# A change to a kernel

A Trainium2 kernel in Tile. Each change is traced through the code before it is run; then its result is given, and at the end why.

## The inputs

From the reference program:

~~~python
D_MODEL = 1024
BATCH = 1
SEQ = 1024
DEPTH = 2
N_A_LAYERS = DEPTH // 2
N_B_LAYERS = DEPTH - N_A_LAYERS
S5_GROUP = 16
S5_GROUPS = D_MODEL // S5_GROUP
S5_STATE = 64
DT_MIN = 0.001
DT_MAX = 0.1
SB_HEADS = 16
SB_HEAD_DIM = D_MODEL // SB_HEADS
Q_BLOCK = 128
D_FF = 4 * D_MODEL
DEEPNORM_ALPHA = (2.0 * DEPTH) ** 0.25
DEEPNORM_BETA = (8.0 * DEPTH) ** -0.25
LN_EPS = 1e-5
kernel_name = "s5_stickbreaking_yoco_deepnorm"
~~~

The reference program's inputs, by name, type and shape:

~~~text
x: float32 [1, 1024, 1024]
s5_w_in: float32 [1, 1024, 1024]
s5_lambda_re: float32 [1, 64, 64]
s5_lambda_im: float32 [1, 64, 64]
s5_b_re: float32 [1, 64, 64, 16]
s5_b_im: float32 [1, 64, 64, 16]
s5_c_re: float32 [1, 64, 16, 64]
s5_c_im: float32 [1, 64, 16, 64]
s5_d: float32 [1, 1024]
s5_log_step: float32 [1, 64]
s5_w_glu: float32 [1, 1024, 1024]
s5_b_glu: float32 [1, 1024]
s5_w_out: float32 [1, 1024, 1024]
sb_w_kv: float32 [1024, 2048]
sb_w_q: float32 [1, 1024, 1024]
sb_w_out: float32 [1, 1024, 1024]
mlp_w1: float32 [2, 1024, 4096]
mlp_b1: float32 [2, 4096]
mlp_w2: float32 [2, 4096, 1024]
mlp_b2: float32 [2, 1024]
ln_mix_g: float32 [2, 1024]
ln_mix_b: float32 [2, 1024]
ln_mlp_g: float32 [2, 1024]
ln_mlp_b: float32 [2, 1024]
~~~

## The kernel

This version passes the check below. Parts that the changes do not touch are left out, as marked.

~~~python
import math
from contextlib import ExitStack
import concourse.bass as bass
import concourse.tile as tile
from concourse import mybir
from concourse.masks import make_identity
from concourse._compat import with_exitstack
F32 = mybir.dt.float32
F32R = mybir.dt.float32r
AF = mybir.ActivationFunctionType
ALU = mybir.AluOpType
PSUM = bass.MemoryType.PSUM
DRAM = bass.MemoryType.DRAM
P = 128
D = 1024
S = 1024
KD = D // P
FF = 4096
NG = 64
NST = 64
GH = 16
T8 = 8
NC = S // T8
HEADS = 16
HD = 64
HF = 512
ALPHA = 4.0 ** 0.25
EPS = 1e-5
LAG = 2
NP = FF // P // 2
CH = 4
TWO_PI = 2.0 * math.pi
# ... lines 33 to 35 left out
MAGIC = 1.5 * 2.0 ** 23
PI_IN = 3.1415925
GELU_C = math.sqrt(2.0 / math.pi)
GELU_A = 0.044715
@with_exitstack
def trunk(ctx, tc, A, out):
    nc = tc.nc
    act, dve, pool, pe, dma = nc.scalar, nc.vector, nc.gpsimd, nc.tensor, nc.sync
    cst = ctx.enter_context(tc.tile_pool(name="cst", bufs=1))
    drp = ctx.enter_context(tc.tile_pool(name="drp", bufs=1, space=DRAM))
    acts = ctx.enter_context(ExitStack())
    actp = acts.enter_context(tc.tile_pool(name="actp", bufs=4))
    def mkpool(st, name, bufs, space=None, side=None):
        kw = {"space": space} if space is not None else {}
        if side:
            kw["side"] = side
        return st.enter_context(tc.tile_pool(name=name, bufs=bufs, reuse_waits="tile", **kw))
    ident = cst.tile([P, P], F32, name="ident")
    make_identity(nc, ident)
    ones = cst.tile([P, 1], F32, name="ones")
    dve.memset(ones, 1.0)
    warm = cst.tile([P, 1], F32, name="warm")
    act.copy(warm, ones)
    nhalf = cst.tile([P, 1], F32, name="nhalf")
    dve.memset(nhalf, -0.5)
    bglu = cst.tile([P, KD], F32, name="bglu")
    b1s = [cst.tile([P, FF // P], F32, name=f"b1_{l}") for l in range(2)]
    def load_biases():
        dma.dma_start(bglu, A["b_glu"])
        for l in range(2):
            dma.dma_start(b1s[l], A["b1"][l])
    x2_d = drp.tile([S, D], F32, name="x2_d")
    x_d = [drp.tile([S, D], F32, name=f"xm{l}_d") for l in range(2)]
    h_d = drp.tile([NP, 7, P, HF], F32, name="h_d")
    v_d = drp.tile([HEADS, KD, P, P], F32R, name="v_d")
    o_d = drp.tile([2, D, S], F32, name="o_d")
    class Act:
        def __init__(self, pl, tag, name):
            self.t = [pl.tile([P, KD // 2, S], F32R, tag=tag, name=f"{name}{q}") for q in range(2)]
        def __getitem__(self, i):
            k = i[1]
            q = (k.start if isinstance(k, slice) else k) // 4
            k = slice(k.start - 4 * q, k.stop - 4 * q) if isinstance(k, slice) else k - 4 * q
            return self.t[q][(i[0], k) + tuple(i[2:])]
    def act_tiles(pl, tag, name):
        return [Act(pl, tag, f"{name}_{x}") for x in "hl"]
    def half(h):
        return slice(h * HF, (h + 1) * HF)
    def tok(t):
        return slice(t * P, (t + 1) * P)
    def dense_fm(ps, w, xa, ks=range(KD), hs=(0, 1)):
        for k in ks:
            wh, wl = w[k]
            for h in hs:
                pe.matmul(ps[h], wh, xa[0][:, k, half(h)], start=(k == 0), stop=False)
            for h in hs:
                pe.matmul(ps[h], wh, xa[1][:, k, half(h)], start=False, stop=False)
            for h in hs:
                pe.matmul(ps[h], wl, xa[0][:, k, half(h)], start=False, stop=(k == KD - 1))
    def dense_tm(ps, xa, t, ws, ks=range(KD)):
        for k in ks:
            wh, wl = ws[k]
            pe.matmul(ps, xa[0][:, k, tok(t)], wh, start=(k == 0), stop=False)
            pe.matmul(ps, xa[0][:, k, tok(t)], wl, start=False, stop=False)
            pe.matmul(ps, xa[1][:, k, tok(t)], wh, start=False, stop=(k == KD - 1))
    def split(hi, lo, src):
        act.copy(hi, src)
        dve.tensor_sub(lo, src, hi)
    def load_w(pl, src, name, cols=D, raw=None, tag="w"):
        out = []
        for c in range(cols // HF):
            t = pl.tile([P, 2, HF], F32R, tag=tag, name=f"w_{name}{c}")
            r = raw
            if r is None:
                r = raws[-1].tile([P, HF], F32, tag="raw", name=f"r_{name}{c}")
                dma.dma_start(r, src[:, c] if len(src.shape) == 3 else src[:, half(c)])
            split(t[:, 0], t[:, 1], r)
            out.append((t[:, 0], t[:, 1]))
        return out
    raws = []
    class Slots:
        def __init__(self, pools):
            self.pools, self.n = pools, 0
        def load(self, src, name):
            return load_w(self.next(), src, name)
        def next(self):
            self.n += 1
            return self.pools[(self.n - 1) % len(self.pools)]
        def of(self, src, name):
            return load_w(self.next(), None, name, HF, src)[0]
    def rows2(w, j, cols):
        return w[2 * j * P:2 * (j + 1) * P, cols].rearrange("(a p) f -> p a f", p=P)
    def flat(ws):
        return sum(ws, [])
    def by_k(w):
        return [tuple(v[:, tok(q)] for v in c) for c in w for q in range(HF // P)]
    def bcast(pl, src, name, tag=None):
        t = pl.tile([P, D], F32, tag=tag or name, name=name)
        dma.dma_start(t, src.to_broadcast([P, D]))
        return t
    class LayerNorm:
        def __init__(self, pl, y, g, b, nm, last=False, dst=None, gp=None, late=False):
            self.pl, self.y, self.g, self.b, self.nm, self.last, self.dst = pl, y, g, b, nm, last, dst
            self.gp, self.late = gp, late
            self.st = pl.tile([P, 2, 6], F32, tag="bnst", name=f"st{nm}", bufs=8)
        def stats(self, *hs):
            for h in hs or (0, 1):
                dve.bn_stats(self.st[:, h], self.y[:, half(h)])
        def center(self):
            pl, y, nm = self.pl, self.y, self.nm
            mv = pl.tile([P, 2], F32, tag="bnmv", name=f"mv{nm}", bufs=4)
            dve.bn_aggr(mv, self.st)
            ve = pl.tile([P, 2], F32, tag="bnve", name=f"ve{nm}", bufs=4)
            dve.tensor_scalar(ve[:, 0:1], mv[:, 1:2], EPS, None, op0=ALU.add)
            dve.tensor_scalar(ve[:, 1:2], mv[:, 0:1], -1.0, None, op0=ALU.mult)
            self.rs = pl.tile([P, 1], F32, tag="bnrs", name=f"rs{nm}", bufs=4)
            pool.tensor_tensor(self.rs, ve[:, 0:1], nhalf, op=ALU.pow)
            for c in self.parts():
                act.activation(y[:, c], y[:, c], AF.Identity, bias=ve[:, 1:2])
        def parts(self):
            return [half(0), half(1)] if self.last else [slice(0, D)]
        def scale(self):
            y = self.y
            for h in range(2) if self.gp else ():
                c = half(h)
                dve.scalar_tensor_tensor(y[:, c], y[:, c], self.rs, self.gp[h], op0=ALU.mult, op1=ALU.mult)
                if self.late:
                    dve.tensor_add(y[:, c], y[:, c], self.b[:, c])
                    dma.dma_start(self.dst[:, c], y[:, c])
            if self.gp and not self.late:
                pool.tensor_add(y, y, self.b)
                dma.dma_start(self.dst, y)
# ... lines 168 to 172 left out
    def transpose(psp, tag, y, kq, nm):
        pt = psp.tile([P, 4, P], F32, tag=tag, name=f"pt{nm}")
        for k in range(4):
            pe.transpose(pt[:, k], y[:, tok(kq * 4 + k)], ident)
        return pt
    def transpose_split(psp, tag, y, t, xa, nm):
        for kq in range(2):
            pt = transpose(psp, tag, y, kq, f"{nm}_{t}{kq}")
            ks = slice(kq * 4, kq * 4 + 4)
            split(xa[0][:, ks, tok(t)], xa[1][:, ks, tok(t)], pt)
    class XOps:
        def __init__(self, pl, nm):
            self.nm, self.t2 = nm, {}
            self.op = {n_: self.two(pl, "act", n_) for n_ in ("B11", "B21", "B22")}
            self.ring = pl.tile([P, 2, 4, HF], F32, tag="act", name=f"{nm}ring")
        def two(self, pl, tag, n_):
            t = pl.tile([P, 2, KD // 2, HF], F32R, tag=tag, name=f"{self.nm}{n_}")
            return t[:, 0], t[:, 1]
        def put(self, psp, tag, n_, src, t):
            pt = psp.tile([P, 4, P], F32, tag=tag, name=f"pt{self.nm}{n_}{t}")
            for k in range(4):
                pe.transpose(pt[:, k], src[:, tok(k)], ident)
            h_, l_ = [v[:, :, tok(t % 4)] for v in self.op[n_]]
            split(h_, l_, pt)
        def first(self, psp, tag, y, t):
            for n_, h in (("B11", 0), ("B21", 1)):
                self.put(psp, tag, n_, y[t][:, half(h)], t)
        def more(self, tp_, tag):
            for n_ in ("T1", "T2", "T3", "T4"):
                self.op[n_] = self.two(tp_, tag, n_)
        def sums(self, y, t):
            a0, a1, b0, b1 = [y[t - 4 * j][:, half(h)] for j in (1, 0) for h in range(2)]
            dve.tensor_sub(a0, a0, b0)
            t2 = self.t2[t] = raws[-1].tile([P, HF], F32, tag="raw", name=f"{self.nm}t2{t}")
            dve.tensor_add(t2, a0, b1)
            dve.tensor_sub(b0, b1, b0)
            dve.tensor_sub(a1, t2, a1)
        def second(self, psp, tag, y, t):
            self.put(psp, tag, "B22", y[t][:, half(1)], t)
        def third(self, psp, tag, y, t):
            self.put(psp, tag, "T1", y[t - 4][:, half(0)], t)
            self.put(psp, tag, "T2", self.t2.pop(t), t)
            self.put(psp, tag, "T3", y[t][:, half(0)], t)
            self.put(psp, tag, "T4", y[t - 4][:, half(1)], t)
    gT = None
    glu, wbs = ExitStack(), ExitStack()
    with ExitStack() as ph:
        sp = mkpool(ph, "s5f", 1)
        up_ = mkpool(ph, "s5u", 2)
        rs_ = ExitStack()
        wp = mkpool(rs_, "s5w", 8, side="right")
        prs = ExitStack()
        pr = mkpool(prs, "s5p", 1, side="right")
        NQ = 32
        def small(nm, shape=(P, NQ)):
            return pr.tile(list(shape), F32, tag=nm, name=nm)
        lr, li, ls = small("lr"), small("li"), small("ls")
        x_in = {}
        def load_x(k, h):
            x_in[k, h] = xp.tile([P, HF], F32, tag="xraw", name=f"xr{k}{h}")
            dma.dma_start(x_in[k, h], A["xT"][tok(k), half(h)])
# ... lines 234 to 237 left out
        raw0 = raws[-1].tile([P, HF], F32, tag="raw", name="r_win000")
# ... lines 239 to 243 left out
        di = [sp.tile([P, 4, 32], F32, name=f"di{x}") for x in range(2)]
        dsk = sp.tile([32, NG], F32, name="dsk")
        Dm = [sp.tile([P, 4, P], F32, name=f"Dm{x}") for x in range(2)]
        Mt = sp.tile([P, 4, NC], F32, name="Mt")
        pool.memset(Mt, 0.0)
        VTs = [sp.tile([P, 4, T8 + 1, GH], F32, name=f"VT{x}") for x in range(2)]
# ... lines 250 to 277 left out
        NS = 8
# ... lines 279 to 299 left out
        def cmul(o, a, b, n):
            u, w = t1[:, :n], t2[:, :n]
            dve.tensor_mul(u, a[0], b[0])
            dve.tensor_mul(w, a[1], b[1])
            dve.tensor_sub(o[0], u, w)
            dve.tensor_mul(u, a[0], b[1])
            dve.tensor_mul(w, a[1], b[0])
            dve.tensor_add(o[1], u, w)
        def bcn(x, n):
            return [v.unsqueeze(1).to_broadcast([P, n, NQ]) for v in x]
# ... lines 310 to 338 left out
        X1 = sp.tile([P, 8, 2, NQ], F32, name="X1")
        X2 = sp.tile([P, 8, 2, NQ], F32, name="X2")
        Q1 = sp.tile([P, 9, 2, NQ], F32, name="Q1")
        Q2 = sp.tile([P, 9, 2, NQ], F32, name="Q2")
        M8 = sp.tile([P, 2, NQ], F32, name="M8")
# ... lines 344 to 347 left out
        TA = [sp.tile([P, NQ, 8], F32, name=f"TA{x}") for x in range(2)]
        TB = [sp.tile([P, NQ, 16], F32, name=f"TB{x}") for x in range(2)]
# ... lines 350 to 358 left out
        u_sb = [up_.tile([P, 32, T8, GH], F32, tag="u", name=f"u{n}") for n in range(2)]
        def load_w_in(n, k, raw=None):
            return load_w(wp, A["w_in"][tok(k), half(n)], f"win{n}{k}", HF, raw)[0]
        def u_mm(ps, w, k, j):
            pe.matmul(ps, xT[0][:, k, tok(j)], w[0], start=(k == 0), stop=False)
            pe.matmul(ps, xT[0][:, k, tok(j)], w[1], start=False, stop=False)
            pe.matmul(ps, xT[1][:, k, tok(j)], w[0], start=False, stop=(k == KD - 1))
        pbs = {}
        def load_bc(n):
            if n not in pbs:
                pbs[n] = sp.tile([P, 4, 4, GH], F32, tag="pb", name=f"pb{n}", bufs=2)
                dma.dma_start(pbs[n], A["s5bc"][n])
        def u_out(n, j, ps):
            act.copy(u_sb[n][:, :, j], ps.rearrange("p (g h) -> p g h", h=GH))
        with ExitStack() as ph2:
            psa = mkpool(ph2, "psa", 8, PSUM)
            ps = [psa.tile([P, HF], F32, tag="u", name=f"pa{j}") for j in range(T8)]
# ... lines 376 to 397 left out
        psu = mkpool(glu, "psu", 2, PSUM)
        ps1 = mkpool(glu, "ps1", 2, PSUM)
        def tmp(name, sh):
            t = tp.tile([P, 4 * 9 * GH], F32, tag="tmp", name=name, bufs=1)[:, :sh[1] * sh[2] * sh[3]]
            return t.rearrange("p (a b c) -> p a b c", a=sh[1], b=sh[2])
        def outer_tables(i):
# ... lines 404 to 407 left out
            cc = tp.tile(sh, F32, tag="cc", name=f"cc{i}", bufs=1)
            sc = tp.tile(sh, F32, tag="sc", name=f"sc{i}", bufs=1)
# ... lines 410 to 419 left out
            for hh in range(2):
                r = slice(hh * 64, hh * 64 + 64)
                pair = []
                for tag, src in (("C", cc), ("S", sc)):
                    t_ = tp.tile([P, 4, NC], F32, tag=tag, name=f"{tag}{i}{hh}", bufs=2)
# ... lines 425 to 429 left out
        class Half:
            def __init__(self, n):
                self.n, self.i, self.hh = n, n // 2, n % 2
                self.nm = f"_{n}"
                self.qs = slice(self.i * 4, self.i * 4 + 4)
                self.g0 = 4 * n
            def t(self, tag, shape=(P, 4, NC), bufs=1):
                return tp.tile(list(shape), F32, tag=tag, name=f"{tag}{self.nm}", bufs=bufs)
            def coef(self, tabs, m):
                sh = [P, 4, m, GH]
                return [v[:, 0:m, self.hh, self.qs].rearrange("p m q -> p q m") for v in tabs], sh
            def product(self, out, x, c, sh):
                t = tmp(f"t{c}{self.nm}", sh)
                x = [v.unsqueeze(3).to_broadcast(sh) for v in x]
                b = [pbs[self.n][:, c + y].unsqueeze(2).to_broadcast(sh) for y in range(2)]
                dve.tensor_mul(out, x[0], b[0])
                dve.tensor_mul(t, x[1], b[1])
                dve.tensor_add(out, out, t)
            def v_coef(self):
                self.VT = VTs[self.hh]
                xx, sh = self.coef((X1, X2), T8)
                self.product(self.VT[:, :, 0:T8], [v[:, :, ::-1] for v in xx], 0, sh)
            def v_trans(self):
                pv = ps1.tile([P, 4, P], F32, tag="pv", name=f"pv{self.nm}")
                for q in range(4):
                    pe.transpose(pv[:, q], self.VT[:, q, 0:T8].rearrange("p j h -> p (j h)"), ident)
                self.V, self.Vs = self.t("V"), self.t("Vs")
                act.copy(self.V, pv)
                act.copy(self.Vs[:, :, 0:64], pv[:, :, 64:128])
                act.mul(self.Vs[:, :, 64:128], pv[:, :, 0:64], -1.0)
            def w_coef(self):
                self.WW = self.t("WW", (P, 4, 9, GH), 2)
                xx, sh = self.coef((Q1, Q2), 9)
                self.product(self.WW, xx, 2, sh)
            def decay(self):
                c = 4 * self.i
                for q in range(4):
                    act.activation(di[self.hh][0:32, q], ident[0:32, 0:32], AF.Copy,
                                   scale=dsk[:, self.g0 + q:self.g0 + q + 1])
                act.copy(Mt[:, :, 1:], M8[:, self.hh, c:c + 4].unsqueeze(2).to_broadcast([P, 4, NC - 1]))
            def kern(self):
                pk = ps1.tile([32, 4, P], F32, tag="pv", name=f"pk{self.nm}")
                VT, WW = self.VT, self.WW
                pe.matmul(pk[:, :, 0:32], ident[:, 0:32], di[self.hh], start=True, stop=False,
                          skip_group_check=True)
                for q in range(4):
                    pe.matmul(pk[:, q, 0:GH], VT[:, q, 7:9].rearrange("p j h -> p (j h)"), WW[:, q, 0],
                              start=False, stop=False, skip_group_check=True)
                    pe.matmul(pk[:, q, GH:], VT[:, q, 6:8].rearrange("p j h -> p (j h)"),
                              WW[:, q, 0:7].rearrange("p m h -> p (m h)"), start=False, stop=q == 3,
                              skip_group_check=True)
                self.D = Dm[self.n % 2]
                self.W2 = self.t("W2", (P, 4, T8, GH))
                act.copy(self.W2[0:64], self.WW[64:128, :, 1:9])
                act.mul(self.W2[64:128], self.WW[0:64, :, 1:9], -1.0)
                for a in range(4):
                    act.copy(self.D[32 * a:32 * a + 32, :, 32 * a:], pk[:, :, 0:P - 32 * a])
            def u_trans(self):
                pu = ps1.tile([P, 4, P], F32, tag="pv", name=f"pU{self.nm}")
                for q in range(4):
                    pe.transpose(pu[:, q], u_sb[self.n // 8][:, (self.g0 + q) % 32].rearrange("p j h -> p (j h)"), ident)
                self.U = self.t("U", bufs=2)
                act.copy(self.U, pu)
            def into(self):
                p1 = ps1.tile([P, 4, NC], F32, tag="p12", name=f"p1{self.nm}")
                p2 = ps1.tile([P, 4, NC], F32, tag="p12", name=f"p2{self.nm}")
# ... lines 496 to 500 left out
                R = self.R = self.t("R")
# ... lines 502 to 505 left out
            def scan(self):
                R = self.R
                f = lambda v: v.rearrange("p q c -> p (q c)")
                dve.tensor_tensor_scan(out=f(R), data0=f(Mt), data1=f(R), initial=0.0, op0=ALU.mult,
                                       op1=ALU.add)
                self.Rc = self.t("Rc")
                self.Rs = tp.tile([P, 4, NC], F32, tag="v2", name=f"Rs{self.nm}")
                pool.memset(self.Rc[:, :, 0:1], 0.0)
                pool.memset(self.Rs[:, :, 0:1], 0.0)
                dve.tensor_mul(self.Rs[:, :, 1:], R[:, :, 0:NC - 1], self.S[:, :, 0:NC - 1])
                dve.tensor_mul(self.Rc[:, :, 1:], R[:, :, 0:NC - 1], self.C[:, :, 0:NC - 1])
            def y_mm(self):
                py = self.py = ps1.tile([P, T8, 4, GH], F32, tag="py", name=f"py{self.nm}")
                for q in range(4):
                    pe.matmul(py[:, :, q], self.U[:, q], self.D[:, q], start=True, stop=False)
                    pe.matmul(py[:, :, q], self.Rc[:, q], self.WW[:, q, 1:9].rearrange("p m h -> p (m h)"),
                              start=False, stop=False)
                    pe.matmul(py[:, :, q], self.Rs[:, q], self.W2[:, q].rearrange("p m h -> p (m h)"),
                              start=False, stop=True)
                s_ = self.s = self.t("gs", (P, T8, 4, GH))
                act.activation(s_, py, AF.Square)
            def gelu1(self):
                dve.scalar_tensor_tensor(self.s, self.s, 1.0 / GELU_A, self.py, op0=ALU.add, op1=ALU.mult)
                act.activation(self.s, self.s, AF.Tanh, scale=GELU_C * GELU_A)
            def gelu2(self):
                if self.hh == 0:
                    zts[self.i] = self.t("zt", (P, T8, 8, GH), bufs=3)
                f = lambda v: v.rearrange("p j q h -> p j (q h)")
                dve.scalar_tensor_tensor(f(zts[self.i][:, :, 4 * self.hh:4 * self.hh + 4]), f(self.s), 1.0, f(self.py),
                                         op0=ALU.add, op1=ALU.mult)
        def z_out(i):
            for jq in range(2):
                pz = psu.tile([P, 4, NC], F32, tag="u", name=f"pz{i}{jq}")
                for j in range(4):
                    pe.transpose(pz[:, j], zts[i][:, jq * 4 + j].rearrange("p g h -> p (g h)"), ident)
                hi, lo = [v[:, i, half(jq)].rearrange("p (j c) -> p j c", j=4) for v in gT]
                act.mul(hi, pz, 0.5)
                dve.scalar_tensor_tensor(lo, pz, 0.5, hi, op0=ALU.mult, op1=ALU.subtract)
        def stage_b(js):
            for j in js:
                ps = psu.tile([P, HF], F32, tag="u", name=f"pb{j}")
                for k in range(KD):
                    u_mm(ps, w_b[k], k, j)
                    yield
                u_out(1, j, ps)
        wg, pg = {}, {}
        def glu_w(f):
            wg[f] = by_k(wsl.load(A["w_glu"][f], f"glu{f}"))
        def glu_ps(f):
            pl, tag = ((ps1, "p12"), (ps1, "pv"), (ps1, "py"), (psu, "u"))[f % 4]
            pg[f] = [pl.tile([P, HF], F32, tag=tag, name=f"pg{f}{h}") for h in range(2)]
        def glu_ahead():
            for f in range(2):
                glu_ps(f)
                for k in range(KD - 1):
                    dense_fm(pg[f], wg[f], gT, [k])
                    yield
        tabs, zts = {}, {}
        NH = 2 * KD
        NE = 6
        GS = (6, 1, 1, 1, 0), (3, 2, 0, 0, 0)
        FS = (2,1,1,1,1)
        H = [Half(n) for n in range(NH)]
        for _ in stage_b([0]):
# ... lines 570 to 572 left out
        for n in range(-3, NH + 1):
            cur = H[n] if 0 <= n < NH else None
            nx = H[n + 1] if 0 <= n + 1 < NH else None
            nx2 = H[n + 2] if 0 <= n + 2 < NH else None
            nx3 = H[n + 3] if n + 3 < NH else None
            def fill(i):
                if n < NE:
                    for _ in range(FS[i]):
                        next(bunits, None)
                elif n >= NH - 1:
                    for _ in range(GS[n - NH + 1][i]):
                        next(gunits, None)
            if n == NE:
                for _ in bunits:
                    pass
                rs_.close()
                gT = act_tiles(actp, "act", "gT")
                raws.append(mkpool(ctx, "wr", 3, side="right"))
                wa = mkpool(ctx, "wa", 4, side="right")
                wsl = Slots([wa] * 2)
                for f in range(2):
                    glu_w(f)
                gunits = glu_ahead()
            if nx3:
                load_bc(n + 3)
            if nx:
                nx.decay()
# ... lines 600 to 617 left out
            fill(4)
            if nx3 and nx3.hh == 0:
                tabs[nx3.i] = outer_tables(nx3.i)
            if n >= NE:
                if zwait:
                    z_out(zwait.pop(0))
            if cur:
                cur.gelu2()
            if cur and cur.hh == 1:
                zwait.append(cur.i)
    wb = mkpool(wbs, "wb", 4, side="right")
    wsl.pools += [wb] * 2
    def proj_ln(ph, wk, load1, xa, xo, xd, y_load, g_src, b_src, nm, y_tiles, ahead, pre={}, kd=0):
        cp = mkpool(ph, f"{nm}c", 1)
        psy = mkpool(ph, f"{nm}y", 4, PSUM)
        pst = mkpool(ph, f"{nm}t", 4 - len(pre), PSUM)
        g, b = bcast(cp, g_src, f"{nm}g"), bcast(cp, b_src, f"{nm}b")
        for t in range(8):
            y_load(t)
        late, nxt, lns = [], [], {}
        def add(t, py, n):
            ys = y_tiles[t][:, half(n)]
            dve.scalar_tensor_tensor(ys, ys, ALPHA, py, op0=ALU.mult, op1=ALU.add)
        def norm(t):
            lns[t] = LayerNorm(cp, y_tiles[t], g, b, f"{nm}{t}", t == 7, xd[tok(t)])
            lns[t].stats()
            lns[t].center()
        def trans():
            if late:
                t = late.pop(0)
                xo.first(pst, "t", y_tiles, t)
        for n in range(2):
            for ts in (range(4), range(4, 8)) if n == 0 else (range(4), (4, 5), (6, 7)):
                pys = {t: pre[t] if n == 0 and t in pre else psy.tile([P, HF], F32, tag="y", name=f"{nm}py{n}{t}")
                       for t in ts}
                if n == 0 or ts[0]:
                    for j in range(KD // 2):
                        for t in ts:
                            k0 = kd if n == 0 and t in pre else 0
                            dense_tm(pys[t], xa, t, wk, range(max(k0, 2 * j), 2 * j + 2))
                        if ts[0] and n == 0:
                            nxt += load1(j)
                        if n == 1:
                            trans()
                            if ts[0] == 6:
                                ahead(j)
                                if j >= 2:
                                    xo.sums(y_tiles, 2 + j)
                                    xo.second(pst, "t", y_tiles, 2 + j)
                    for t in ts:
                        add(t, pys[t], n)
                    for t in ts if n else ():
                        norm(t)
                    if n and ts[0] == 4:
                        for t in ts:
                            lns[t].scale()
                else:
                    for t in ts:
                        dense_tm(pys[t], xa, t, wk)
                        add(t, pys[t], n)
                        norm(t)
                        lns[t].scale()
                        late.append(t)
                        if len(late) > LAG:
                            trans()
            wk = nxt
        return [lns[t].scale for t in (6, 7)]
    PROD = ("M1", "M5", "M6", "M3", "M7", "M2", "M4")
    XOP = {"M1": "B11", "M5": "T1", "M6": "T2", "M3": "B22", "M7": "T3", "M2": "B21", "M4": "T4"}
    def w1_src(l, p, i, j):
        return A["w1"][l, 2 * p + i][:, half(j)]
    def mlp_up(l, xo, y_tiles, w1, nm, ypool, tpool, tag, wb, uside, rest, down):
        ps = ExitStack()
        psA = mkpool(ps, f"{nm}A", 4, PSUM)
        psX = mkpool(ps, f"{nm}X", 4, PSUM)
        banks = {}
        def bank(p, m):
            c = "A" if m in ("M1", "M6", "M7", "M4") else "C" if m in ("M5", "M3") else "B"
            if (p, c) not in banks:
                banks[p, c] = (psA if c == "A" else psX).tile([P, HF], F32, tag="p", name=f"{nm}{c}{p}")
            return banks[p, c]
        def prod(p, m, w):
            ps_, (xh, xl) = bank(p, m), xo.op[XOP[m]]
            first = m in ("M1", "M5", "M2")
            for k, (wh, wl) in enumerate(by_k([w])):
                pe.matmul(ps_, wh, xh[:, k], start=first and k == 0, stop=False, skip_group_check=True)
                pe.matmul(ps_, wh, xl[:, k], start=False, stop=False, skip_group_check=True)
                pe.matmul(ps_, wl, xh[:, k], start=False, stop=k == 3, skip_group_check=True)
        xo.more(tpool, tag)
        raw, sums, tmp, hs = {}, {}, {}, {}
        IJ = ((0, 0), (0, 1), (1, 0), (1, 1))
        def load_raw(p):
            for q, (i, j) in enumerate(IJ):
                raw[p, i, j] = xo.ring[:, p % 2, q]
                dma.dma_start(raw[p, i, j], w1_src(l, p, i, j))
        load_raw(0)
        load_raw(1)
        EA = 4
        kp = []
        def early(q):
            p, m = q // 2, "M1" if q % 2 == 0 else "M2"
            prod(p, m, w1[q])
            if m == "M2":
                if not p % 2:
                    kp.append(wb.tile([P, 2, HF], F32, tag="w", name=f"{nm}kM2{p}"))
                tmp[p, m] = kp[-1][:, p % 2]
                act.copy(tmp[p, m], bank(p, m))
        def w_early(q, pl):
            w1.append(load_w(pl, w1_src(l, q // 2, 0, q % 2), f"{nm}1_{q}", HF)[0])
# ... lines 727 to 729 left out
        rest[0]()
        w_early(4, wb)
        w_early(5, wb)
        rest[1]()
        early(2)
# ... lines 735 to 754 left out
        def operand(p, m):
# ... lines 756 to 758 left out
            else:
                src = raws[-1].tile([P, HF], F32, tag="raw", name=f"{nm}s{m}{p}")
# ... lines 761 to 770 left out
        def keep(p, m):
            t = tmp[p, m] = mp.tile([P, HF], F32, tag="m", name=f"{nm}k{m}{p}")
            act.copy(t, bank(p, m))
        def finish(p, n_, src, sign, i):
            h = hs[p, n_]
            act.activation(h, src, AF.Relu, bias=b1s[l][:, 2 * p + i:2 * p + i + 1], scale=sign)
            act.activation(h, h, AF.Square)
        def h_new(p, n_):
            hs[p, n_] = hp.tile([P, HF], F32, tag="h", name=f"{nm}h{n_}{p}")
            return hs[p, n_]
        def store(p, n_, q):
            pool.dma_start(h_d[p, q], hs[p, n_])
        def add(p, n_, a, b, op=ALU.add):
            dve.tensor_tensor(h_new(p, n_), a, b, op=op)
# ... lines 785 to 795 left out
                def s1():
                    add(p, "s1", hs[p, "A21"], hs[p, "A22"])
                    store(p, "s1", 1)
# ... lines 799 to 807 left out
                def s23():
                    h_new(p, "s2")
                    dve.scalar_tensor_tensor(hs[p, "s2"], hs[p, "s1"], -1.0, hs[p, "A11"], op0=ALU.mult,
                                             op1=ALU.subtract)
                    store(p, "s2", 2)
                    add(p, "s3", hs[p, "A11"], hs[p, "A21"])
                    store(p, "s3", 4)
                def s4():
                    add(p, "s4", hs[p, "A12"], hs[p, "s2"], ALU.subtract)
                    store(p, "s4", 3)
# ... lines 818 to 823 left out
        LA = 2
        NSTEPS = len(steps)
# ... lines 826 to 855 left out
    class Down:
        HQ = {"M1": 0, "M5": 1, "M6": 2, "M3": 3, "M7": 4, "M2": 5, "M4": 6}
        ORDER = ("M1", "M2", "M5", "M6", "M3", "M7", "M4")
        PARTS = ((0, 0), (1, 0), (0, 1), (1, 1))
        def __init__(self, l, nm, xd, wb, last, then=None):
            self.l, self.nm, self.xd, self.wb, self.last, self.then = l, nm, xd, wb, last, then
            self.sl = Slots([wa] * 4 + [wb] * 4)
            self.raw, self.hraw, self.ready = {}, {}, {}
            self.st = ExitStack()
            self.units = [(c, m, p) for c in range(NP // CH) for m in self.ORDER for p in range(c * CH, (c + 1) * CH)]
        def room(self):
            self.pf = mkpool(self.st, f"{self.nm}pf", 4, side="right")
            b2 = mkpool(self.st, f"{self.nm}b", 1, side="right")
            self.b2 = bcast(b2, A["b2"][self.l], f"{self.nm}b2")
        def tile(self, pl, nm_, tag):
            return pl.tile([P, HF], F32, tag=tag, name=f"{self.nm}{nm_}")
        def ahead(self, i, n, ring):
            q, r = divmod(i - 12, 5)
            if 0 <= q < 16:
                xs = self.xd[tok(q // 2), half(q % 2)]
                if r == 0:
                    self.yt = self.tile(self.pf, f"ya{q}", "p")
# ... lines 878 to 895 left out
        def load_raw(self, p, parts, pl=None, to=None):
            for i, n in parts:
                t = to if to is not None else self.tile(pl or self.wr2, f"r{p}{i}{n}", "p" if pl else f"r{i}{n}")
                self.raw[p, i, n] = t
                dma.dma_start(t, A["w2"][self.l, 2 * p + i][:, half(n)])
        def load_h(self, p, m, pl=None, to=None):
            t = self.hraw[p, m] = to if to is not None else self.tile(pl or self.hr, f"h{m}{p}", "p" if pl else "h")
            dma.dma_start(t, h_d[p, self.HQ[m]])
        def prep_h(self, p, m):
            return self.sl.of(self.hraw.pop((p, m)), f"{self.nm}H{m}{p}")
# ... lines 906 to 918 left out
        def bank(self, m, t):
            return self.banks["C" if m in ("M5", "M3", "M2") else "A"][t]
        def unit(self, p, m, ops, ts, first, last):
            (hh, hl), (wh, wl) = ops
            for t in ts:
                ps_ = self.bank(m, t)
                pe.matmul(ps_, hh[:, tok(t)], wh, start=first, stop=False, skip_group_check=True)
                pe.matmul(ps_, hh[:, tok(t)], wl, start=False, stop=False, skip_group_check=True)
                pe.matmul(ps_, hl[:, tok(t)], wh, start=False, stop=last, skip_group_check=True)
        def evict(self, m, t):
            a, n, op = {"M1": (0, 0, ALU.add), "M5": (4, 1, ALU.subtract), "M6": (0, 1, ALU.add),
                        "M3": (0, 1, ALU.add), "M7": (4, 1, ALU.subtract), "M2": (0, 0, ALU.add),
                        "M4": (4, 0, ALU.subtract)}[m]
            ys = self.y[a + t][:, half(n)]
            dve.tensor_tensor(ys, ys, self.bank(m, t), op=op)
        def load_y(self, a, n):
            for t in range(a, a + 4):
                dma.dma_start(self.y[t][:, half(n)], self.xd[tok(t), half(n)])
        def run(self, ph):
# ... lines 938 to 945 left out
            self.y = [yp.tile([P, D], F32, tag="y", name=f"{nm}y{t}") for t in range(8)]
# ... lines 947 to 954 left out
            def ln(t):
                lns[t] = LayerNorm(cp, self.y[t], gb[0], gb[1], f"{nm}{t}", t == 7,
                                   (out if self.last else x2_d)[tok(t)], gp, t > 4)
            def ln_a(t):
                lns[t].stats(1)
                lns[t].center()
            def ls(t):
                lns[t].scale()
            def trans(t):
                if then:
                    transpose_split(psC, "p", self.y[t], t, xn, nm)
            LA = 3
            LH = 2
            N = len(units)
            TP = 3
            for i in range(-LA, N):
# ... lines 971 to 995 left out
                if q == 0 and m in ("M1", "M5", "M2"):
                    pl = psC if m in ("M5", "M2") else psA
                    bk = [pl.tile([P, HF], F32, tag="p", name=f"{nm}{m}{c}{t}") for t in range(4)]
# ... lines 999 to 1006 left out
                if fin and m == "M7" and q == 0:
# ... lines 1008 to 1010 left out
                    else:
                        gp = [psC.tile([P, HF], F32, tag="p", name=f"{nm}g{h}") for h in range(2)]
# ... lines 1013 to 1038 left out
                if end:
                    self.evict(m, 0)
                    self.evict(m, 1)
                    if hw:
                        c, m_, p = units[i + LA]
                        hw.append(self.prep_w(p, m_))
                        ready[p, m_] = hw
                        if m_ == "M4" and c + 1 < NP // CH:
                            self.load_raw(p + CH, self.PARTS)
                    self.evict(m, 2)
                    self.evict(m, 3)
                for f, a in queue.pop(0) if queue else ():
                    f(a)
                if fin and m == "M7" and q == CH - 1:
                    for t in range(4, 8):
                        ln(t)
                        if not then:
                            lns[t].stats(1)
                if fin and m == "M5":
                    ln(q)
                    lns[q].stats(0)
            if then:
                for k in range(KD):
                    then.load(0, then.wv)
                then.xa = xn
                then.run(psA, trans, lns, self.sl)
            else:
# ... lines 1066 to 1068 left out
    def w1_ahead(l, w1):
        def one(j):
            w1.append(load_w(wa, w1_src(l, j // 2, 0, j % 2), f"m{l}1_{j}", HF)[0])
        return one
    class VProject:
        def begin(self, ph):
            self.vp = mkpool(ph, "vp", 3)
            self.wv = mkpool(ph, "vw", KD)
            self.ws = [[], []]
        def load(self, n, pl):
            k = len(self.ws[n])
            if k == KD:
                return
            r = raws[-1].tile([P, HF], F32, tag="raw", name=f"r_v{n}{k}")
            dma.dma_start(r, A["w_kv"][tok(k), D + n * HF:D + (n + 1) * HF])
            t = pl.tile([P, 2, HF], F32R, tag="w", name=f"w_v{n}{k}")
            split(t[:, 0], t[:, 1], r)
            self.ws[n].append((t[:, 0], t[:, 1]))
        def out(self, n, t, pv):
            vt = self.vp.tile([P, S], F32R, tag="vt", name=f"vt{n}{t}").rearrange("p (h e) -> p h e", e=P)
            split(vt[:, :, 0:HD], vt[:, :, HD:], pv.rearrange("p (h d) -> p h d", d=HD))
            pool.dma_start(v_d[n * 8:(n + 1) * 8, t].rearrange("h s e -> s h e"), vt)
        def run(self, psA, trans, lns, sl):
            def mm(n, t):
                pv = psA.tile([P, HF], F32, tag="p", name=f"pv{n}{t}")
                dense_tm(pv, self.xa, t, self.ws[n])
                self.out(n, t, pv)
            for t in (2, 3):
# ... lines 1097 to 1100 left out
            for t in range(8):
# ... lines 1102 to 1105 left out
                if t < 6:
                    if t > 1:
                        lns[2 + t].scale()
                    trans(t + 2)
                self.load(1, sl.next())
            for t in range(8):
                mm(1, t)
                if t == 4:
                    self.wk0 = by_k(load_w(wa, A["w_k"][0], "k0"))
    with ExitStack() as ph:
        with ExitStack() as ph1:
# ... lines 1117 to 1120 left out
            y_tiles = [yp.tile([P, D], F32, tag="y", name=f"y0_{t}") for t in range(8)]
            with ExitStack() as ph2:
                zp = mkpool(ph2, "gz", 2)
                def glu_out(f, ps):
                    for h in range(2):
                        z = zp.tile([P, HF], F32, tag="z", name=f"zg{f}{h}")
                        pool.tensor_add(z, gT[0][:, f, half(h)], gT[1][:, f, half(h)])
                        gt = zp.tile([P, HF], F32, tag="gt", name=f"gt{f}{h}")
                        act.activation(gt, ps[h], AF.Sigmoid, bias=bglu[:, f:f + 1])
                        dve.tensor_mul(gt, gt, z)
                        src = gt.rearrange("p (j c) -> p j c", j=4)
                        hv, lv = [v[:, f].rearrange("p (c j) -> p j c", j=8)[:, 4 * h:4 * h + 4] for v in gg]
                        split(hv, lv, src)
                wo = []
                def ahead(i):
                    if i < KD:
                        glu_w(i)
                    else:
                        wo.append(wsl.load(rows2(A["w_out"], i - KD, half(0)), f"so0{i - KD}"))
                for f in range(KD):
                    ahead(f + 2)
                    if f < 2:
                        dense_fm(pg[f], wg[f], gT, [KD - 1])
                    else:
                        glu_ps(f)
                        dense_fm(pg[f], wg[f], gT)
                    if f == KD - 1:
                        ahead(KD + 2)
                    glu_out(f, pg[f])
                ahead(KD + 3)
            glu.close()
            def y_load(t):
                dma.dma_start(y_tiles[t], A["x"][tok(t)])
# ... lines 1154 to 1158 left out
            vpr = VProject()
            down = Down(0, "d0", x_d[0], wb, False, vpr)
            mlp_up(0, xo, y_tiles, w1, "m0", yst, bp, "gg", wb, "right", rest, down)
        with ExitStack() as ph1:
            x2T = down.run(ph1)
    wbs.close()
    oj = ExitStack()
    qt = mkpool(oj, "aqt", 1)
    psj = mkpool(oj, "psj", 2, PSUM)
    pre, wo = {}, []
    PT = range(2)
    def load_so(j, n):
        w = A["sb_out"]
        if j < 2:
            return load_w(wa, rows2(w, j, half(n)), f"ao{n}{j}")
        return [load_w(qt, w[tok(k), half(n)], f"ao{n}{k}", HF, tag=f"{'kq'[k // 2 % 2]}{'hl'[k % 2]}")[0]
                for k in (2 * j, 2 * j + 1)]
    with ExitStack() as ph:
# ... lines 1177 to 1183 left out
        def load_p(nm, p):
            return by_k(load_w(wa, A[f"w_{nm}"][p], f"{nm}{p}"))
        def project_all():
            seq = [(nm, p) for p in range(KD) for nm in "kq"]
            nxt = vpr.wk0
            for i, (nm, p) in enumerate(seq):
# ... lines 1190 to 1192 left out
                hi, lo = hl = [qt.tile([P, S], F32R, tag=f"{nm}{y}", name=f"{nm}{y}{p}") for y in "hl"]
                for h in range(2):
                    ps = psj.tile([P, HF], F32, tag="j", name=f"pj{nm}{p}{h}")
                    for k in range(KD):
                        dense_fm({h: ps}, w, x2T, [k], (h,))
                        yield
                    split(hi[:, half(h)], lo[:, half(h)], ps)
                prs[p][nm] = hl
                if nm == "q":
                    stack(p, 0)
                    yield
        def stack(p, x):
            r = slice(x * 64, x * 64 + 64)
            out = {}
            for nm, parts in (("kh", "hh"), ("kl", "ll"), ("q", "hl")):
                t_ = qp.tile([P, S], F32R, tag=f"{nm}s{x}", name=f"{nm}s{p}{x}")
                for b_ in range(2):
                    pool.dma_start(t_[b_ * 64:b_ * 64 + 64], prs[p][nm[0]]["hl".index(parts[b_])][r])
                out[nm] = t_
            heads[2 * p + x] = out
        class Step:
            def __init__(self, n):
                self.p, self.x, self.t = n // 16, n // 8 % 2, n % 8
                self.h = n // 8
                self.ns = (self.t + 1) * P
                self.nm = f"{self.h}_{self.t}"
            def scores(self):
                if self.t == 0:
                    self.v = ap_.tile([P, KD, P], F32R, tag="v", name=f"v{self.h}", bufs=2)
# ... lines 1222 to 1226 left out
                be = self.be = ap_.tile([P, S], F32, tag="be", name=f"be{self.nm}", bufs=3)
                qq = self.qq = ap_.tile([P, S], F32, tag="qq", name=f"qq{self.nm}", bufs=3)
                for s0 in range(0, ns, HF):
                    s1 = min(ns, s0 + HF)
                    pz = pss.tile([P, HF], F32, tag="z", name=f"pz{self.nm}{s0}")[:, :s1 - s0]
                    pe.matmul(pz, hd["q"][:, tok(t)], hd["kh"][:, s0:s1], start=True, stop=False)
                    pe.matmul(pz, hd["q"][:, tok(t)], hd["kl"][:, s0:s1], start=False, stop=True)
                    act.activation(qq[:, s0:s1], pz, AF.Sigmoid, scale=-0.125)
# ... lines 1235 to 1238 left out
            def weights(self):
                ns, be, qq = self.ns, self.be, self.qq
                rev = qq[:, 0:ns][:, ::-1]
                dve.tensor_tensor_scan(out=rev, data0=rev, data1=rev, initial=1.0, op0=ALU.mult, op1=ALU.bypass)
                dve.tensor_mul(be[:, 0:ns - 1], be[:, 0:ns - 1], qq[:, 1:ns])
            def trans(self):
                t, e = self.t, self.t % 2
                if e == 0:
                    self.w = [tw.tile([P, KD, 2, P], F32R, tag=f"wT{y}", name=f"wT{y}{self.nm}") for y in "hl"]
                else:
                    self.w = ST[8 * self.h + t - 1].w
                for s0 in range(0, t + 1, 4):
                    nb = min(4, t + 1 - s0)
                    pt = pst.tile([P, 4, P], F32, tag="t", name=f"pt{self.nm}{s0}")
                    for b_ in range(nb):
                        pe.transpose(pt[:, b_], self.be[:, tok(s0 + b_)], ident)
                    split(*[w_[:, s0:s0 + nb, e] for w_ in self.w], pt[:, :nb])
            def out(self):
                tp_, v = self.t // 2, self.v
                wh, wl = self.w
                po = pso.tile([P, 2, P], F32, tag="o", name=f"po{self.nm}")
# ... lines 1260 to 1266 left out
                ob = tw.tile([P, 2 * P], F32, tag="ob", name=f"ob{self.nm}")
# ... lines 1268 to 1273 left out
        UN = 4 * KD + 1
        for _ in range(UN):
            next(units)
        NSTEP = 8 * HEADS
        ST = [Step(n) for n in range(NSTEP)]
        UE = 6
# ... lines 1280 to 1288 left out
        def load_o(k, h):
            z, z2 = [raws[-1].tile([P, HF], F32, tag="raw", name=f"ol{k}{h}{b_}") for b_ in range(2)]
            for b_, z_ in enumerate((z, z2)):
                dma.dma_start(z_, o_d[b_, tok(k), half(h)])
            dve.tensor_add(z, z, z2)
            split(oT[0][:, k, half(h)], oT[1][:, k, half(h)], z)
        def out_ahead():
            for t in PT:
                pre[t] = psj.tile([P, HF], F32, tag="j", name=f"aopy0{t}")
# ... lines 1298 to 1327 left out
    with ExitStack() as ph:
# ... lines 1329 to 1331 left out
        with ExitStack() as ph2:
# ... lines 1333 to 1337 left out
            y_tiles = [yp.tile([P, D], F32, tag="y", name=f"y2_{t}") for t in range(8)]
            def y_load2(t):
                dma.dma_start(y_tiles[t], x2_d[tok(t)])
# ... lines 1341 to 1347 left out
        wb = mkpool(ctx, "wb1", 4)
# ... lines 1349 to 1353 left out
def _layout(inp):
# ... lines 1355 to 1362 left out
    def fm(w):
        n = w.shape[1] // P
        return c(w.reshape(KD, P, n, P).transpose(2, 1, 0, 3).reshape(n, P, KD * P))
# ... lines 1366 to 1379 left out
    def compact(a):
        return c(a.reshape(KD, 2, 4, NST).transpose(1, 3, 0, 2).reshape(P, 32))
# ... lines 1382 to 1384 left out
    r["d"] = c(np.tile(f["s5_d"][0].reshape(NG, GH).T, (2, 1)))
# ... lines 1386 to 1391 left out
def kernel(**inputs):
# ... lines 1393 to 1398 left out
    for k, a in arrays.items():
        feed[f"in_{k}"] = a
        aps[k] = nc.dram_tensor(f"in_{k}", a.shape, mybir.dt.from_np(a.dtype), kind="ExternalInput").ap()
    out = nc.dram_tensor("out_0", (S, D), F32, kind="ExternalOutput").ap()
# ... lines 1403 to 1407 left out
~~~

## The check

Each version is built for the chip and then run in the instruction-level simulator with its race detector on. The run must end, and the outputs must be finite and agree with the reference within bounds. A version can fail by a data race, a semaphore race, a deadlock, NaN or inf, wrong values, a read of memory that it has not written, or a refusal by the build. The simulator fills memory that was never written with NaN and refuses most reads of bytes that still belong to an earlier tile. Tile gives a tile its slot at its first write; tiles of one tag take their slots in the order in which the code first writes them, while other ready work may be reordered; a deadlock over slots is found when the kernel is built.

## Change 1, to the kernel above

~~~diff
--- before.py
+++ after.py
@@ -83,11 +83,11 @@
         return slice(h * HF, (h + 1) * HF)
     def tok(t):
         return slice(t * P, (t + 1) * P)
-    def dense_fm(ps, w, xa, ks=range(KD), hs=(0, 1)):
+    def dense_fm(ps, w, xa, ks=range(KD), hs=(0, 1), begin=0):
         for k in ks:
             wh, wl = w[k]
             for h in hs:
-                pe.matmul(ps[h], wh, xa[0][:, k, half(h)], start=(k == 0), stop=False)
+                pe.matmul(ps[h], wh, xa[0][:, k, half(h)], start=(k == begin), stop=False)
             for h in hs:
                 pe.matmul(ps[h], wh, xa[1][:, k, half(h)], start=False, stop=False)
             for h in hs:
@@ -123,6 +123,12 @@
             return self.pools[(self.n - 1) % len(self.pools)]
         def of(self, src, name):
             return load_w(self.next(), None, name, HF, src)[0]
+    class Both:
+        def __init__(self, pools):
+            self.pools, self.n = pools, 0
+        def tile(self, *a, **k):
+            self.n += 1
+            return self.pools[(self.n - 1) % 2].tile(*a, **k)
     def rows2(w, j, cols):
         return w[2 * j * P:2 * (j + 1) * P, cols].rearrange("(a p) f -> p a f", p=P)
     def flat(ws):
@@ -548,22 +554,36 @@
                     u_mm(ps, w_b[k], k, j)
                     yield
                 u_out(1, j, ps)
-        wg, pg = {}, {}
+        wg, pg, pgs = {}, {}, {}
+        KH = KD // 2
         def glu_w(f):
             wg[f] = by_k(wsl.load(A["w_glu"][f], f"glu{f}"))
         def glu_ps(f):
             pl, tag = ((ps1, "p12"), (ps1, "pv"), (ps1, "py"), (psu, "u"))[f % 4]
             pg[f] = [pl.tile([P, HF], F32, tag=tag, name=f"pg{f}{h}") for h in range(2)]
+        def glu_first():
+            for f in range(2):
+                s_ = wba.tile([P, 2, HF], F32, tag="w", name=f"pgs{f}")
+                for h in range(2):
+                    ps = psu.tile([P, HF], F32, tag="u", name=f"pgf{f}{h}")
+                    for k in range(KH):
+                        wh, wl = wg[f][k]
+                        for i, (w, x) in enumerate(((wh, gT[0]), (wh, gT[1]), (wl, gT[0]))):
+                            pe.matmul(ps, w, x[:, k, half(h)], start=k + i == 0, stop=k == KH - 1 and i == 2)
+                        if k % 2:
+                            yield
+                    pgs[f, h] = s_[:, h]
+                    act.copy(pgs[f, h], ps)
         def glu_ahead():
             for f in range(2):
                 glu_ps(f)
-                for k in range(KD - 1):
-                    dense_fm(pg[f], wg[f], gT, [k])
+                for k in range(KH, KD - 1):
+                    dense_fm(pg[f], wg[f], gT, [k], begin=KH)
                     yield
         tabs, zts = {}, {}
         NH = 2 * KD
         NE = 6
-        GS = (6, 1, 1, 1, 0), (3, 2, 0, 0, 0)
+        GS = (2, 1, 1, 0, 0), (2, 0, 0, 0, 0)
         FS = (2,1,1,1,1)
         H = [Half(n) for n in range(NH)]
         for _ in stage_b([0]):
@@ -582,6 +602,8 @@
                 elif n >= NH - 1:
                     for _ in range(GS[n - NH + 1][i]):
                         next(gunits, None)
+                elif n > NH // 2 and i in (0, 2):
+                    next(gfirst, None)
             if n == NE:
                 for _ in bunits:
                     pass
@@ -593,6 +615,8 @@
                 for f in range(2):
                     glu_w(f)
                 gunits = glu_ahead()
+                wba = mkpool(wbs, "wba", 2, side="right")
+                gfirst = glu_first()
             if nx3:
                 load_bc(n + 3)
             if nx:
@@ -625,7 +649,7 @@
                 cur.gelu2()
             if cur and cur.hh == 1:
                 zwait.append(cur.i)
-    wb = mkpool(wbs, "wb", 4, side="right")
+    wb = Both([mkpool(wbs, "wbb", 2, side="right"), wba])
     wsl.pools += [wb] * 2
     def proj_ln(ph, wk, load1, xa, xo, xd, y_load, g_src, b_src, nm, y_tiles, ahead, pre={}, kd=0):
         cp = mkpool(ph, f"{nm}c", 1)
@@ -1123,6 +1147,8 @@
                 zp = mkpool(ph2, "gz", 2)
                 def glu_out(f, ps):
                     for h in range(2):
+                        if (f, h) in pgs:
+                            dve.tensor_add(ps[h], ps[h], pgs[f, h])
                         z = zp.tile([P, HF], F32, tag="z", name=f"zg{f}{h}")
                         pool.tensor_add(z, gT[0][:, f, half(h)], gT[1][:, f, half(h)])
                         gt = zp.tile([P, HF], F32, tag="gt", name=f"gt{f}{h}")
~~~

### Trace

1. The diff, hunk by hunk.
- `dense_fm` gains `begin=0`; `start=(k == begin)`; `stop` stays at `k == KD - 1`.
- New class `Both`: alternates `tile()` between two pools.
- New `pgs`, `KH = 4`, generator `glu_first`: tile `s_` [128, 2, 512] F32 from `wba` (tag "w"), PSUM `ps` from `psu` (tag "u"), reads `wg[f][k]` and `gT[..][:, k, half(h)]` for k = 0..3. `glu_ahead` now runs k = 4..6 with `begin=KH`. `GS` shrinks.
- `fill`: new branch, `next(gfirst)` for n > 8 and i in (0, 2).
- At n == NE: pool `wba` (2 bufs, on `wbs`), `gfirst` created.
- `wb` becomes `Both([wbb (2 bufs), wba])`.
- `glu_out`: `dve.tensor_add(ps[h], ps[h], pgs[f, h])` for f = 0, 1.

2. Is every `gT` block written before `glu_first` reads it? `z_out(i)` writes `v[:, i, half(jq)]` for both halves and both hi and lo. `zwait.append(cur.i)` happens at the end of odd n, so block i joins at n = 2i+1. At most one pop per trip from n = 6, after `fill(4)`: n=6 pops 0, n=7 pops 1, n=8 pops 2 (3 was appended at the end of n=7), n=9 pops 3, n=10 pops 4. At n = 9, `fill(0)` runs f=0, h=0, k=0,1 and yields; blocks 0 and 1 exist. `fill(2)` at n = 9 runs k=2,3, and `z_out(3)` sits below `fill(4)` in the same trip. Block 3 was appended at the end of n=7, so the queue needs recounting.

3. The recount. Before n=6 the queue holds 0, 1, 2 (from n=1, 3, 5). n=6: pop 0, queue [1,2]. n=7: pop 1, then append 3, queue [2,3]. n=8: pop 2, queue [3]. n=9: `fill(0)`..`fill(4)`, then pop 3. On the printed lines, `fill(2)` at n=9 is traced with `gT[..][:, 3]` still unwritten. Lines 600 to 617 are left out and hold the `fill(0..3)` calls. `Act.__getitem__` maps k=3 to tile `t[0]`, row 3; rows 0 to 2 of that tile are written, so the tile has its slot and only row 3 is missing.

4. Cross-check against a constant of the passing code. Old `glu_ahead` at n = 15: `GS[0] = (6,1,1,1,0)`; `fill(0)` runs f=0, k=0..5, `fill(1)` runs k=6. Continuing the queue: n=9 appends 4, n=10 pops 4, n=11 appends 5, n=12 pops 5, n=13 appends 6, n=14 pops 6, n=15 appends 7, n=16 pops 7. So k ≤ 6 at n=15 agrees with block 6 written at n=14, and k=7 is deferred to the later `[KD - 1]` call. The count fits, but the queue has caught up by then, so it does not fix the early pops. The printed form `if n >= NE:` / `if zwait:` shows at most one pop per trip; the schedule of step 3 stands on those lines.

5. Does the condition really fire at n=9? `NH // 2 = 8`, `n > 8` holds at 9; `n < NE` and `n >= NH - 1` are false. The generator yields at `if k % 2`, so after k=1 and after k=3. First `next`: k=0, 1. Second `next`: k=2, 3. `FS` and `GS` have five entries and `fill(4)` is printed last, so `fill(0)` and `fill(2)` lie before it. Both precede `z_out(zwait.pop(0))` of n=9.

6. Following it. The matmul `pe.matmul(ps, w, x[:, 3, half(0)], ...)` for f=0 is traced before the `act.mul(hi, pz, 0.5)` of `z_out(3)`. Dependencies come from trace order: the read has no earlier writer of row 3, and the later write is ordered after the read. The slot belongs to pool `actp` tag "act" (4 bufs); `gT` is created only at n == NE, after `rs_.close()` and the draining of `bunits`, the readers of `xT`. The creation of `xT` is left out. If it used these slots, row 3 still holds an earlier tile's bytes and the simulator refuses the read; if it did not, the bytes were never written. Either way `pgs[0, 0]` is built from bytes that `gT` has not written.

7. Are there enough calls to finish `gfirst`? n = 9..14 gives 12 calls. Four (f, h) pairs × 2 yields = 8, and the 9th call runs the final `act.copy(pgs[1, 1], ps)` at n=13. All four `pgs` entries are written, and later pairs start at n=10, after block 3.

8. Slots of `psu` tag "u", 2 bufs. A `pgf` tile stays open from one call to the copy in the third: pgf00 opens at n=9 `fill(0)`, is copied at n=10 `fill(0)`. In between `z_out(3)` takes two `pz` tiles in turn; each is released by its `act.mul` and `scalar_tensor_tensor`. If Tile hands out any free slot, both use the one left. If the second `pz` must reuse pgf00's slot, it waits for a ScalarE copy traced later, which depends only on matmuls traced earlier; whether the scheduler can move that copy ahead is not settled by the printed lines. A build deadlock here is possible, not shown.

9. Accumulation. Each `ps` [128, 512] F32 is one bank with `start` at k=0, i=0 and `stop` at k=3, i=2. `glu_ahead` starts at k=4; `GS` sums to 4 + 2 = 6 = 2 × 3 yields. At n=15: f=0 k=4,5,6, then f=1 k=4; at n=16: k=5,6. The closing call `dense_fm(pg[f], wg[f], gT, [KD - 1])` has `begin=0`, so k=7 has `start=False` and accumulates. The sum covers k=0..7 once `pgs` is added.

10. The new add. One PSUM input, one SBUF input, fp32 write to PSUM; the Trainium skill, "PSUM — Partial Sum Buffer", allows VectorE one PSUM tensor input and 4-byte writes. It follows the group's last matmul and precedes the Sigmoid on the same tile, so Tile orders all three.

11. Slots of `wba`. `pgs0` and `pgs1` hold both until `glu_out(0)` and `glu_out(1)`. `wsl` is [wa, wa, wb, wb]: `glu_w(2)` takes wbb, wba; `glu_w(3)` takes wbb, wba. glu2's second tile needs `pgs0` released by `glu_out(0)`, traced after `ahead(2)`; its `split` is on ScalarE and VectorE. `glu_out(0)` needs only k=7 with `wg[0]`, so the data graph has no cycle.

12. Space. `wba` is 2 × 4 KiB = 8 KiB per partition, now live during the S5 phase. The phase's total cannot be formed from the printed lines. It is opened on the right side after `wa`, and `wbb` after it, as `wb` was.

13. Weighing. Possible but unshown: a refusal for space (step 12) or a slot deadlock (step 8), either of which would come at build. Certain on every schedule from the printed lines: at n=9 `fill(2)` reads `gT` row 3 before `z_out(3)` writes it (steps 3, 5, 6). The forecast is a build that succeeds and a run that stops on that read of memory `gT` has not written.

Verdict before the run: it reads memory that it has not written, or goes out of bounds (chance of passing: 14 in 100).

### Result

The version read memory that it had not written, or went out of bounds.

~~~text
RuntimeError: Attempt to read data for sbuf tensor gT_h0_1658 (id: 259) accessed memory that's potentially conflicting with
  - xT_h0_318 (line 74, id: 67)
~~~

## Trying a fix

Steps 3, 5 and 6 found this. `gT_h0` holds rows 0 to 3; its unwritten row 3 still belongs to `xT_h0`, as the message says. The guard `n > NH // 2` opens one trip early; a repair must start at n = 10 and leave nine pulls.

~~~diff
--- before.py
+++ after.py
@@ -603,5 +603,5 @@
                     for _ in range(GS[n - NH + 1][i]):
                         next(gunits, None)
-                elif n > NH // 2 and i in (0, 2):
+                elif n > NH // 2 + 1 and i in (0, 2):
                     next(gfirst, None)
             if n == NE:
~~~

The first pull now comes at n = 10, after `z_out(3)` of n = 9, so rows 0 to 3 are written. Trips 10 to 14 give ten pulls, and the ninth, `fill(0)` at n = 14, makes the last copy. The build already accepted pools and an open `pgf` tile beside two `pz` tiles; that pattern moves one trip later. A changed schedule or a fault behind the read remains possible, but is less likely than a pass. Chance of passing: 88 in 100.

The patched version passed the check.

The pass confirms the later start and the ten pulls for nine needed; the patched version was not run on a chip. The patch cures the fault: the early work starts one trip later, and all of it is still done before n = 15. The message names two tensors, not "row 3". "must start at n = 10" is too strong: at n = 9 `fill(0)` reads only rows 0 and 1, both written. The places of `fill(0)` to `fill(3)` rest on left-out lines.

## Why change 1 failed

The rule comes from the check and the message: for most reads, a matmul's operand here among them, a tile's bytes must be written under its name before they are read. The order comes from the code. Before the change, `glu_ahead` read `gT` only from n = 15, after `z_out` had written blocks 0 to 6, and block 7 was left to the later `[KD - 1]` call. A chip would also be harmed (not run): the k = 3 terms of `pgs[0, 0]` would be computed from bytes that `gT` had not written, which in `gT_h0` are stale bytes of `xT_h0`.

The trace in hindsight. Step 3 decided the case by counting the `zwait` pops, with step 5 placing `fill(2)` of n = 9 ahead of `z_out(3)`; both hold. They rested on left-out lines for the position of `fill(0)` to `fill(3)`; the message and the repair agree with that placement. Step 6 left open whether `xT` had used the slot: the message names `xT_h0` as the earlier owner. The doubts of step 8 (slot deadlock in `psu`) and step 12 (space for `wba`) are settled: the failing version built and ran up to the refused read. Neither was a second fault; the patched version keeps those allocations and passed.

To carry over. When a change moves a consumer earlier into a pipelined loop through a generator, count the trip and position at which each block is written, queue delay included, and compare with the indices that each `next` call reads on the first trips where the new condition fires.
